# A change to a kernel

A Trainium2 kernel in raw Bass. Each change is traced through the code before it is run; then its result is given, and at the end why.

## The inputs

From the reference program:

~~~python
D_MODEL = 2048
BATCH = 1
SEQ = 256
DEPTH = 1
SGU_WIDTH = D_MODEL // 2
SGU_CHUNK = 128
SGU_GROUPS = 8
SGU_GROUP_DIM = SGU_WIDTH // SGU_GROUPS
HY_WIDTH = D_MODEL // 2
HY_ORDER = 2
HY_SHORT = 3
HY_EMB = 33
HY_BANDS = (HY_EMB - 1) // 2
HY_FILTER_HIDDEN = 64
HY_DIRS = 2
HY_DECAY_TARGET = 1e-2
HY_FAST_DECAY = 0.3
HY_SLOW_DECAY = 1.5
HY_FILTER_INIT_SCALE = 0.05
N_BRANCHES = 2
D_FF = 4 * D_MODEL
IN_WIDTH = 2 * SGU_WIDTH + (HY_ORDER + 1) * HY_WIDTH + N_BRANCHES * D_MODEL
N_MOD = 6
DEEPNORM_ALPHA = (2.0 * DEPTH) ** 0.25
DEEPNORM_BETA = (8.0 * DEPTH) ** -0.25
LN_EPS = 1e-5
DEPTH_2 = 2
PLE_DIM = 256
POOL_EXPAND = 2
E_POOL = POOL_EXPAND * D_MODEL
POOL_WINDOWS = (2, 4, 8, 16)
N_POOL_GROUPS = len(POOL_WINDOWS)
G_POOL = E_POOL // N_POOL_GROUPS
N_HEADS = D_MODEL // 128
Q_RANK = 512
KV_RANK = 512
NOPE_DIM = 128
ROPE_DIM = 64
V_DIM = 128
QK_DIM = NOPE_DIM + ROPE_DIM
E_MLA = N_HEADS * V_DIM
ROPE_THETA = 10000.0
Q_BLOCK = 128
NEG_INF = -1e30
def setup_inputs(seed=0):
    out = dict(first_inputs(seed))
    for name, value in second_inputs(seed + 1).items():
        if name != "x":
            out[name + "_2"] = value
    return out
def setup_inputs(seed=0):
    import zlib
    import numpy as np
    out = dict(_drawn_inputs(seed))
    spreads = {}
    factors = {'b_ada': 4.589,
     'b_in': 8.0,
     'sgu_ln_g': 8.0,
     'sgu_ln_b': 8.0,
     'sgu_b': 8.0,
     'hy_conv_b': 8.0,
     'hy_w1': 5.372,
     'hy_b1': 8.0,
     'hy_w2': 4.528,
     'hy_b2': 8.0,
     'hy_freq': 8.0,
     'hy_w3': 4.513,
     'b_o': 4.278,
     'b_m1': 8.0,
     'b_m2': 3.976,
     'post_norm_2': 2.74,
     'pool_scale_2': 3.306,
     'mla_q_norm_2': 5.577,
     'mla_kv_norm_2': 3.804,
     'ple_norm_2': 23.172}
    for name, (base, spread) in spreads.items():
        noise = np.random.default_rng([zlib.crc32(name.encode()), seed]).standard_normal(out[name].shape)
        drawn = base * np.exp(spread * noise) if base else spread * noise
        out[name] = __import__('jax').numpy.asarray(drawn.astype(out[name].dtype))
    for name, factor in factors.items():
        out[name] = (out[name] * factor).astype(out[name].dtype)
    return out
~~~

## The kernel

This version passes the check below. Parts that the changes do not touch are left out, as marked.

~~~python
from contextlib import ExitStack
import math
import numpy as np
import concourse.bass as bass
from concourse import mybir
from concourse.alu_op_type import AluOpType as ALU
F32 = mybir.dt.float32
F32R = mybir.dt.float32r
I32 = mybir.dt.int32
ACT = mybir.ActivationFunctionType
AX = mybir.AxisListType
ds = bass.ds
P = 128
S = 256
D = 2048
KT = D // P
W1 = D // 2
FF = 4 * D
CH = 512
# ... lines 20 to 38 left out
def tables():
# ... lines 40 to 49 left out
    deltas = np.abs(np.linspace(math.log(1e-2) / 1.5, math.log(1e-2) / 0.3, W1))[None, :]
    window = np.exp(-lin * deltas)
    pool = np.zeros((4, S, S))
    for j, width in enumerate((2, 4, 8, 16)):
# ... lines 54 to 59 left out
        "k_dft": dft.astype(f32), "k_feats": feats.astype(f32), "k_window": window.astype(f32),
        "k_pool": pool.astype(f32), "k_freq": freq.astype(f32), "k_ident": np.eye(P, dtype=f32),
    }
A2 = [("wwa", "wwa")] * 2
W2 = [("ww", "ww")] * 2
# ... lines 65 to 71 stand in the diff
    ("mla_in", 3, W2), ("k_pe", 1, [("w", "")]), ("w_uq", 1, [("w", "")] * 6), ("w_ukv", 1, [("w", "")] * 8),
    ("w_out", 2, W2), ("proj1", 1, [("ww", "")]), ("gate1", 2, W2),
]
class Stage:
    def __init__(self, kinds, first, rounds, chunks):
        self.first, self.rounds, self.chunks = first, rounds, chunks
        self.pattern = "".join(f + r for f, r in chunks)
        self.length = len(self.pattern)
        self.kinds = kinds
        self.size = UNIT
        assert rounds == 1 or self.length % SLOTS == 0
    def _line(self, of, i, at_least=False):
        values = [of(r) for r in range(self.rounds)]
        if isinstance(i, int):
            return values[i]
        slope = of(self.rounds - 1) - of(self.rounds - 2) if self.rounds > 1 else 0
        offset = max(v - slope * r for r, v in enumerate(values) if r)
        assert at_least or all(v == offset + slope * r for r, v in enumerate(values))
        return i * slope + offset
    def load(self, i, j):
        return self._line(lambda r: self.first + r * self.length + j, i)
    def before(self, kind, i, j):
        return self._line(lambda r: self.kinds[:self.first + r * self.length + j].count(kind), i)
    def slot(self, j):
# ... lines 96 to 101 left out
    def half(self, i, j):
        return self._line(lambda r: 2 * self.kinds[:self.first + r * self.length + j].count("w"), i)
    def half_slot(self, j, half):
        return (2 * self.kinds[:self.first + j].count("w") + half) % SLOTS
def stages():
    out, kinds = {}, "".join("".join(f + r for f, r in chunks) * n for _, n, chunks in STREAM)
    first = 0
    for name, rounds, chunks in STREAM:
# ... lines 110 to 113 left out
def rounds(eng, stage, body, last=False):
    n = stage.rounds
    end = n - 1 if last else n
    body(0)
    if end > 1:
        with eng.Fori(1, end) as i:
            body(i)
    if last and n > 1:
        body(n - 1)
def block_kernel(nc, a, out, upto=99, dump=None):
    ctx = ExitStack()
    ST = stages()
# ... lines 126 to 128 left out
    def at(name, kb, shape, dt=F32):
        return nc.alloc_sbuf_tensor_at(name, [P, *shape], dt, offset=16512 + int(kb * KB))
# ... lines 131 to 134 left out
    x_hi = at("x_hi", 80, [KT, S], F32R)
    x_lo = at("x_lo", 96, [KT, S], F32R)
    ya_hi = at("ya_hi", 64, [W1 // P, S], F32R)
    ya_lo = at("ya_lo", 72, [W1 // P, S], F32R)
# ... lines 139 to 152 left out
    vu = at("vu", 140, [2, 2, W1])
    sgu_g = at("sgu_g", 156, [W1])
    sgu_b = at("sgu_b", 160, [W1])
# ... lines 156 to 158 left out
    conv_w = at("conv_w", 172, [4, CH])
    spec = at("spec", 136, [4, CH])
    prod = at("prod", 144, [4, CH])
    part = at("part", 152, [2, CH])
    hy_v = [at(f"hy_v{i}", 156 + 12 * i, [2, CH]) for i in range(2)]
# ... lines 164 to 170 stand in the diff
    mix_b = at("mix_b", 160, [2, CH])
    normed = at("normed", 136, [2, D])
    bias_o = at("bias_o", 128, [D])
    ln_g = at("ln_g", 152, [D])
    ln_b = at("ln_b", 160, [D])
# ... lines 176 to 219 left out
    fm_b = at("fm_b", 203, [P])
    mod = at("mod", 203.5, [6, KT])
# ... lines 222 to 241 left out
    COL = dict(pool_scale=0, q_norm=32, kv_norm=36, sgu_b=40, c=48, ln1_g=64, ln1_b=80, b1=96, b2=97, freq=98)
    ps = ctx.enter_context(nc.psum_tensor("ps", [P, 8, CH], F32))
    fm_ps = [ps[:, 4 + 2 * g:6 + 2 * g, :].rearrange("p a (b s) -> p (a b) s", s=S) for g in range(2)]
# ... lines 245 to 252 left out
    half_used = sem("half_used")
# ... lines 254 to 256 left out
    ada_summed = sem("ada_summed")
    mod_ready = sem("mod_ready")
    pair_empty = sem("pair_empty")
    wide_empty = sem("wide_empty")
    fm_full = sem("fm_full")
    fm_empty = sem("fm_empty")
    fm_hi = sem("fm_hi")
    fm_lo = sem("fm_lo")
# ... lines 265 to 307 left out
    hy_prod = sem("hy_prod")
    hy_i = sem("hy_i")
    hy_gated = sem("hy_gated")
    gate_sig = sem("gate_sig")
    gate_stored = [sem(f"gate_stored{i}") for i in range(2)]
# ... lines 313 to 365 left out
    ADA_ACC = [0, 1, 1, 0, 1, 0]
    ADA_NTH = [1, 1, 2, 2, 3, 3]
    IN_COLS = ([W1, W1 + CH, 0, CH] + [2 * W1 + W1 * part_n + CH * b for b in range(2) for part_n in range(3)] +
               [5 * W1 + CH * n for n in range(8)])
    def chunk_end(st, i, c):
        pattern = "".join(f + r for f, r in st.chunks[:c + 1])
        return st.half(i, pattern.rindex("w")) + 2
    def end(st):
        return st.half(st.rounds - 1, st.length - 1) + 2
    def wait_apart(eng, semaphore, value):
        if not isinstance(value, int):
            eng.wait_ge(ones_set, 4)
        eng.wait_ge(semaphore, value)
    WIDE = ("w_o", "m2", "pool_out", "proj0", "gate0", "w_out", "proj1", "gate1")
    def wait_product(eng, st, t):
        if t == 0:
            eng.wait_ge(first_done, 1 + [ST[name] for name in WIDE].index(st))
        else:
            eng.wait_ge(half_used, end(st))
# ... lines 385 to 387 left out
    def _(sync):
        def load(st, i, j, src):
            slot = st.slot(j)
            kind = st.pattern[j]
            used_w, used_a = st.freed("w", i, j) * 2, st.freed("a", i, j)
            if not isinstance(used_w, int) or used_w > 0:
                wait_apart(sync, lo_split, used_w)
            if not isinstance(used_a, int) or used_a > 0:
                wait_apart(sync, ada_added, used_a)
            size = 1
            for n in src.shape[1:]:
                size *= n
            dst = raw[slot][:, 0:size]
            if len(src.shape) == 3:
                dst = dst.rearrange("p (k n) -> p k n", k=src.shape[1])
            sync.dma_start(dst, src).then_inc(raw_full[slot], 16)
        def by_chunk(w, q, col, kts=4, width=CH):
            return w.rearrange("(k p) n -> p k n", p=P)[:, kts * q:kts * (q + 1), ds(col, width)]
        def by_row(w, k):
            return w.rearrange("(k p) n -> p k n", p=P)[:, ds(k, 1), :]
        w_ada = a["w_ada"][0].rearrange("(k p) n -> p k n", p=P)
        def ada(n, block_n):
            col = ADA_COLS[block_n] * D
            return w_ada[:, ds(n, 1), col:col + D]
        def load_bias(n, col):
            slot = n % 2 if isinstance(n, int) else None
            if n >= 2:
                sync.wait_ge(pair_empty, n - 1)
            sync.dma_start(bias_bc[slot][:], a["b_in"][0, col:col + CH].partition_broadcast(P)) \
                .then_inc(bias_full[slot], 16)
        st = ST["ada"]
        for i in range(8):
            for j in range(4):
                load(st, i, j, ada(4 * (i % 4) + j, i // 4))
        w_in = a["w_in"][0]
        chunk = 0
        kk = 0
        for name in ("in_vu", "in_h", "in_h2", "in_g"):
            st = ST[name]
            for i in range(st.rounds):
                w = 0
                for j, kind in enumerate(st.pattern):
                    if kind == "a":
                        load(st, i, j, ada(kk % 16, 2 + kk // 16))
                        kk += 1
                        continue
                    load(st, i, j, by_chunk(w_in, w % 4, IN_COLS[chunk]))
                    if w % 4 == 2:
                        load_bias(chunk, IN_COLS[chunk])
                    w += 1
                    chunk += w % 4 == 0
        if upto < 2:
# ... lines 440 to 460 stand in the diff
            def body(i):
                w = b = 0
                for j, kind in enumerate(st.pattern):
                    if kind == "a":
                        load(st, i, j, ada(i * 4 + b, 5))
                        b += 1
                    else:
                        load(st, i, j, by_chunk(w_m1, w % 4, i * (2 * CH) + (before + w // 4) * CH))
                        w += 1
            if with_ada:
                for i in range(st.rounds):
                    body(i)
            else:
                rounds(sync, st, body)
        m1("m1a", 0, True)
        m1("m1b", 8, False)
        rows(ST["m2"], a["w_m2"][0])
# ... lines 478 to 480 left out
        def chunks(st, w, col):
# ... lines 482 to 486 left out
        st = ST["pool_g"]
        w_group = a["pool_w_group_2"][0].rearrange("g (k p) n -> p g k n", p=P)
        def pool_round(i):
            j = 0
            for c in range(2):
                for q in range(2):
                    src = w_group[:, ds(i, 1), 4 * q:4 * q + 4, c * CH:(c + 1) * CH].rearrange("p g k n -> p (g k) n")
# ... lines 494 to 505 left out
        st = ST["mla_in"]
# ... lines 507 to 528 left out
    def _(pool):
        steps = [0]
        def then(ins):
            steps[0] += 1
            ins.then_inc(g_step, 1)
            pool.wait_ge(g_step, steps[0])
# ... lines 535 to 539 left out
        def start_acc(b):
            buf = acc[ADA_ACC[b]]
            nc.gpsimd.memset(buf[:], 0.0).then_inc(acc_zeroed, 1)
            pool.wait_ge(acc_zeroed, b + 1)
            col = ADA_COLS[b] * D
            pool.dma_start(buf[0:1, :], a["b_ada"][:, col:col + D]).then_inc(acc_ready[ADA_ACC[b]], 16)
# ... lines 546 to 560 left out
        pool.wait_ge(mod_ready, 2)
# ... lines 562 to 578 left out
        pool.wait_ge(fm_full, 4)
        load_conv_w(0)
        for n in range(6):
            if n == 1:
                start_acc(3)
            pool.wait_ge(zh_stored[n % 2], 16 * (n // 2 + 1))
            col = IN_COLS[4 + n] - 2 * W1
# ... lines 586 to 595 stand in the diff
            pool.wait_ge(conv_w_in, 32 * (n + 1))
            pool.wait_ge(conv_loaded, 48 * (n + 1))
            w = [conv_w[:, j:j + 1, :].to_broadcast([P, 2, CH]) for j in range(4)]
            for j in range(3):
                ins = nc.gpsimd.tensor_tensor(conv_in[:, j], conv_in[:, j], w[j], ALU.mult)
            then(ins)
            then(nc.gpsimd.tensor_tensor(conv_in[:, 0], conv_in[:, 0], conv_in[:, 1], ALU.add))
            then(nc.gpsimd.tensor_tensor(conv_in[:, 0], conv_in[:, 0], conv_in[:, 2], ALU.add))
            if n:
                pool.wait_ge(conv_stored, 16 * n)
            nc.gpsimd.tensor_tensor(conv_out[:], conv_in[:, 0], w[3], ALU.add).then_inc(conv_done, 1)
            pool.wait_ge(conv_done, n + 1)
            pool.dma_start(conv_dram[n], conv_out[:].rearrange("p t n -> p (t n)")).then_inc(conv_stored, 16)
            if n < 5:
                load_conv_w(n + 1)
# ... lines 611 to 616 stand in the diff
            pool.wait_ge(hy_gated, n)
            load_skip(n)
            if n == 1:
                pool.wait_ge(conv_stored, 96)
                load_block(4, hy_x[0][:], hy_x_in[0])
            if n == 2:
# ... lines 623 to 644 stand in the diff
        pool.dma_start(ln_g[:], a["ln1_g"][0].partition_broadcast(P)).then_inc(ln_consts, 16)
        pool.dma_start(ln_b[:], a["ln1_b"][0].partition_broadcast(P)).then_inc(ln_consts, 16)
        def pre_add(bias, gate, ready):
            then(nc.gpsimd.tensor_tensor(bias[:], bias[:], gate[:], ALU.mult))
            for t in range(2):
                then(nc.gpsimd.tensor_scalar(res[:, t], res[:, t], ALPHA, 1.0, ALU.mult, ALU.mult))
                nc.gpsimd.tensor_tensor(res[:, t], res[:, t], bias[:], ALU.add).then_inc(pre_ready, 1)
        pool.wait_ge(mod_ready, 4)
# ... lines 653 to 656 left out
        pool.wait_ge(wide_empty, 2)
        start_acc(5)
        for t in range(2):
            pool.wait_ge(normed_ready, t + 1)
            then(nc.gpsimd.tensor_tensor(res[:, t], normed[:, t], ln_g[:], ALU.mult))
            nc.gpsimd.tensor_tensor(res[:, t], res[:, t], ln_b[:], ALU.add).then_inc(x1_ready, 1)
        pool.wait_ge(x1_ready, 2)
        pool.wait_ge(fm_lo, 16)
# ... lines 665 to 668 left out
        pool.wait_ge(fm_lo, 20)
# ... lines 670 to 673 left out
        pool.wait_ge(wide_empty, 4)
# ... lines 675 to 677 left out
        pool.wait_ge(fm_full, 44)
# ... lines 679 to 684 left out
        pool.wait_ge(half_used, ST["w_ukv"].half(0, 7) + 2)
        then(nc.gpsimd.memset(mask[:], 0.0))
        for b in (0, 2):
            nc.gpsimd.affine_select(out=mask[:, b], in_=mask[:, b], compare_op=ALU.is_ge, fill=NEG, base=0,
                                    pattern=[[-1, P]], channel_multiplier=1).then_inc(mask_ready, 1)
# ... lines 690 to 692 left out
        pool.wait_ge(fm_full, 67)
        pool.dma_start(post_g1[:], a["post_norm_2"][1].partition_broadcast(P)).then_inc(post_in[1], 16)
    @block.tensor
    def _(pe):
        mm = nc.tensor.matmul
        def products(st, i, j, half, kt, hi, lo, banks, first, last, tiles=(0, 1)):
            slot = st.half_slot(j, half)
            pe.wait_ge(lo_split, st.half(i, j) + half + 1)
            for c in range(2):
                wh, wl = (w[slot][:, c * CH:(c + 1) * CH] for w in (w_hi, w_lo))
                k = kt + c if isinstance(kt, int) else kt[0]
                start, stop = (first and c == 0, last and c == 1) if isinstance(kt, int) else (first, last)
                for t in tiles:
                    bank = banks(c, t)
                    xh, xl = (x[:, k, t * P:(t + 1) * P] for x in (hi, lo))
                    mm(bank, xh, wl, start=start, stop=False)
                    mm(bank, xh, wh, start=False, stop=False)
                    ins = mm(bank, xl, wh, start=False, stop=stop)
            if 1 in tiles:
                ins.then_inc(half_used, 1)
            elif last and half == 1:
                ins.then_inc(first_done, 1)
        def pair(m):
            return lambda c, t: ps[:, 2 * m + t, :]
        def wide(half):
            return lambda c, t: ps[:, 4 * t + 2 * half + c, :]
        def chunk(st, i, c, m, m_static, hi, lo, kts=KT):
            j = sum(len(f + r) for f, r in st.chunks[:c])
            if not isinstance(m, int) or m >= 2:
                pe.wait_ge(pair_empty, m - 1)
            kt = 0
            for kind in "".join(st.chunks[c]):
                if kind == "w":
                    for half in range(2):
                        products(st, i, j, half, kt, hi, lo, pair(m_static % 2), kt == 0, kt + 2 == kts)
                        kt += 2
                j += 1
        def turn(g, src, q, slot=None):
            slot = g % 2 if slot is None else slot
            if not isinstance(g, int) or g >= 2:
                pe.wait_ge(fm_empty, g - 1)
            for k in range(4):
                for t in range(2):
                    ins = nc.tensor.transpose(fm_ps[slot][:, k, t * P:(t + 1) * P],
                                              src[:, t, (4 * q + k) * P:(4 * q + k + 1) * P], ident[:])
            ins.then_inc(fm_full, 1)
        def wide_products(st, s, hi, lo, kts, jit=False, kt0=0):
            def body(i):
                j = 0
                for c, kinds in enumerate(st.chunks):
                    n = i * len(st.chunks) + c
                    if s is not None:
# ... lines 745 to 757 stand in the diff
            else:
                for i in range(st.rounds):
                    body(i)
        def turn_heads(g, q):
            pe.wait_ge(fm_empty, g - 1)
            for k in range(4):
                for t in range(2):
                    ins = nc.tensor.transpose(fm_ps[g % 2][:, k, t * P:(t + 1) * P],
                                              q_tm[:, t, 4 * q + k, 0:VD], ident[:])
            ins.then_inc(fm_full, 1)
# ... lines 768 to 806 left out
        def ada_sum(b, bank):
            pe.wait_ge(ada_added, 16 * (b + 1))
            for k in range(KT):
                ins = mm(ps[:, bank, k:k + 1], acc[ADA_ACC[b]][:, k * P:(k + 1) * P], ones[:, 0:1],
                         start=True, stop=True)
            ins.then_inc(ada_summed, 1)
# ... lines 813 to 818 left out
        def first_chunk(st, groups, kts=KT):
            for g in range(4):
                pe.wait_ge(fm_lo, groups + g + 1)
# ... lines 822 to 825 left out
        st = ST["in_vu"]
        pe.wait_ge(mod_ready, 2)
# ... lines 828 to 831 left out
        st = ST["in_h"]
# ... lines 833 to 841 left out
        st = ST["in_h2"]
        for c in range(2):
            chunk(st, 0, c, 8 + c, c, x_hi, x_lo)
        pe.wait_ge(sgu_out, 1)
        turn(4, vu[:, 1], 0)
        turn(5, vu[:, 1], 1)
        pe.wait_ge(fm_empty, 5)
        ada_sum(2, 4)
        def forward(n):
            b, o = n // 2, n % 2
            if n == 0:
                pe.wait_ge(mod_ready, 3)
                pe.wait_ge(fm_empty, 6)
            else:
# ... lines 856 to 863 stand in the diff
                        ins = mm(ps[:, 4 + 2 * m + f, :], dft[:, m, t, f * P:(f + 1) * P], hy_v[b][:, t, :],
                                 start=t == 0, stop=t == 1)
            ins.then_inc(hy_f, 1)
        def inverse(n):
            pe.wait_ge(hy_prod, n + 1)
# ... lines 869 to 874 left out
        st = ST["in_g"]
        for n in range(8):
            chunk(st, n // 2, n % 2, 10 + n, n, x_hi, x_lo)
            if n % 2 == 0:
# ... lines 879 to 898 stand in the diff
        pe.wait_ge(mix_ready, 4)
        turn(11, mixed[1], 0)
        pe.wait_ge(pair_empty, 26)
        pe.wait_ge(ada_added, 16 * 4)
# ... lines 903 to 918 stand in the diff
                    n = i * 2 + (before + c)
                    if isinstance(n, int) and n == 0:
                        first_chunk(st, 12)
                    else:
                        chunk(st, i, c, n + 26, c, x_hi, x_lo)
                    if not isinstance(n, int) or n > 0:
                        pe.wait_ge(pair_empty, n + 26)
                        turn(n + 15, ff_stage[1 - c], 0, slot=(1 + c) % 2)
            return body
        rounds(pe, st, m1_round(st, 0))
        rounds(pe, ST["m1b"], m1_round(ST["m1b"], 8))
        pe.wait_ge(pair_empty, 42)
        turn(31, ff_stage[1], 0)
# ... lines 932 to 934 left out
        ins.then_inc(ada_summed, 1)
        pe.wait_ge(g2_ready, 1)
        pe.wait_ge(fm_empty, 32)
# ... lines 938 to 943 left out
        st = ST["pool_u"]
        def pool_turn(g, n_group, c):
            pe.wait_ge(fm_empty, g - 1)
            slot = (g % 2) if isinstance(g, int) else c
# ... lines 948 to 954 left out
            ins.then_inc(fm_full, 1)
# ... lines 956 to 969 left out
        def pool_g_round(i):
            pe.wait_ge(fm_lo, i * 2 + 38)
# ... lines 972 to 985 left out
        pe.wait_ge(fm_empty, 51)
# ... lines 987 to 991 left out
        ins.then_inc(fm_full, 1)
        pe.wait_ge(pair_empty, 66)
        pe.wait_ge(fm_empty, 53)
        wide_products(ST["pool_out"], 45, x_hi, x_lo, E_POOL // P, jit=True)
        pe.wait_ge(wide_empty, 6)
        wide_products(ST["proj0"], None, p_hi, p_lo, 2)
        pe.wait_ge(wide_empty, 7)
# ... lines 999 to 1002 left out
        pe.wait_ge(fm_empty, 57)
# ... lines 1004 to 1006 left out
        pe.wait_ge(wide_empty, 9)
# ... lines 1008 to 1010 left out
        st = ST["mla_in"]
# ... lines 1012 to 1014 left out
        st = ST["k_pe"]
        pe.wait_ge(pair_empty, 71)
        for half in range(2):
            pe.wait_ge(lo_split, st.half(0, 0) + half + 1)
            slot = st.half_slot(0, half)
# ... lines 1020 to 1028 left out
            ins.then_inc(half_used, 1)
# ... lines 1030 to 1032 left out
        for name, which, kts, m in (("w_uq", 0, 6, 73), ("w_ukv", 1, 8, 79)):
            st = ST[name]
            pe.wait_ge(fm_lo, 62 + which)
# ... lines 1036 to 1083 left out
        pe.wait_ge(fm_empty, 63)
# ... lines 1085 to 1101 left out
        pe.wait_ge(fm_empty, 67)
        wide_products(ST["w_out"], 63, x_hi, x_lo, KT)
        pe.wait_ge(wide_empty, 11)
        wide_products(ST["proj1"], None, p_hi, p_lo, 2, kt0=2)
        pe.wait_ge(wide_empty, 12)
# ... lines 1107 to 1110 left out
        pe.wait_ge(fm_empty, 71)
        wide_products(ST["gate1"], 67, x_hi, x_lo, KT)
    @block.scalar
    def _(act):
        steps = [0]
        def then(ins):
            steps[0] += 1
            ins.then_inc(s_step, 1)
            act.wait_ge(s_step, steps[0])
        def round_unit(st, i, j):
            for half in range(2):
                h = st.half(i, j) + half
                if half == 0:
                    act.wait_ge(raw_full[st.slot(j)], st.landed(i, j))
                if not isinstance(h, int) or h >= SLOTS:
                    act.wait_ge(half_used, h - (SLOTS - 1))
# ... lines 1127 to 1129 left out
        def run(st, i, hook, before=None):
            j = 0
            if before and isinstance(i, int) and i == 0:
                before()
            for c, (front, rest) in enumerate(st.chunks):
                for n, kind in enumerate(front + rest):
                    if n == len(front):
                        hook(i, c)
                    if kind == "w":
                        round_unit(st, i, j)
                    j += 1
                if not rest:
                    hook(i, c)
        def no(i, c):
            pass
        def group(g, s, hi, read):
            group_read(g, s, read)
            group_round(g, s, hi)
        def group_read(g, s, read):
            y = y_fm[s % 2]
# ... lines 1150 to 1156 stand in the diff
                for k in range(4):
                    ins = read(k, y[:, k], ps_g[:, k])
            ins.then_inc(fm_empty, 1)
        def group_round(g, s, hi):
            act.wait_ge(fm_empty, g + 1)
            nc.scalar.copy(hi, y_fm[s % 2][:]).then_inc(fm_hi, 1)
# ... lines 1163 to 1169 left out
        def rows(name):
            return a[name].rearrange("a (k p) -> (a k) p", p=P)
        vectors = [
            (ident[:], a["k_ident"]), (rows_a[0:64, :], rows("b_m1")), (rows_a[64:96, :], rows("pre_norm_2")),
            (rows_a[96:128, :], rows("ple_norm_2")), (pos_i[0:2, :], rows("positions_2")),
            (rows_b[0:32, :], rows("pool_scale_2")), (rows_b[32:36, :], rows("mla_q_norm_2")),
# ... lines 1176 to 1189 left out
        for dst, src in vectors:
            act.dma_start(dst, src).then_inc(vectors_in, 16)
        for n, (dst, src) in enumerate(matrices):
            act.dma_start(dst, src).then_inc(hidden_in if n < 4 else matrices_in, 16)
        act.wait_ge(vectors_out, 1)
        nc.scalar.activation(sig_c[:], fm_b[:, COL["c"]:COL["c"] + KT], ACT.Sigmoid).then_inc(c_sig, 1)
# ... lines 1196 to 1213 left out
        act.wait_ge(mod_ready, 2)
# ... lines 1215 to 1220 left out
        st = ST["in_vu"]
# ... lines 1222 to 1237 left out
        st = ST["in_h"]
# ... lines 1239 to 1241 left out
        def gate(n):
            act.wait_ge(pair_empty, 10 + n + 1)
            nc.scalar.activation(gate_out[n % 2][:], gate_out[n % 2][:], ACT.Sigmoid).then_inc(gate_sig, 1)
            act.wait_ge(gate_sig, n + 1)
            act.dma_start(gate_dram[:, n * CH:(n + 1) * CH].rearrange("(t p) n -> p t n", p=P), gate_out[n % 2][:]) \
                .then_inc(gate_stored[n % 2], 16)
        def in_g(i, c):
# ... lines 1249 to 1251 left out
                for q in range(2):
                    group_read(4 + q, 4 + q, None)
            else:
                gate(n - 1)
            if n == 3:
# ... lines 1257 to 1275 stand in the diff
        run(st, 1, no)
        sums = [0]
        def root(t, src):
            sums[0] += 1
            nc.scalar.activation(normed[:, t], src, ACT.Square, accum_out=ss[:, t, 0:1]).then_inc(squares, 1)
# ... lines 1281 to 1295 left out
        def relu2(n, c):
            wait_apart(act, fm_full, n + 17)
# ... lines 1298 to 1300 left out
            ins.then_inc(fm_empty, 1)
            wait_apart(act, fm_empty, n + 17)
# ... lines 1303 to 1314 left out
        def jit(src, n, c):
            nc.scalar.copy(x_hi[:, 4 * c:4 * c + 4], src[:, ds(n * 4, 4)]).then_inc(fm_hi, 1)
# ... lines 1317 to 1327 left out
        def pool_copy(n, c):
            wait_apart(act, fm_full, n + 37)
            nc.scalar.copy(pooled[:, ds(n * 4, 4)], fm_ps[c]).then_inc(fm_empty, 1)
# ... lines 1331 to 1343 left out
        def pool_sigmoid(i, c):
            n = i * 2 + c
            act.wait_ge(half_used, chunk_end(ST["pool_g"], i, 2 * c + 1))
# ... lines 1347 to 1349 left out
        def pool_scaled(i, c):
            n = i * 2 + c
            act.wait_ge(fm_full, n + 45)
            wait_apart(act, fm_lo, i * 2 + 38)
# ... lines 1354 to 1356 left out
            ins.then_inc(fm_empty, 1)
        def pool_g_hook(i, c):
# ... lines 1359 to 1371 left out
            if c == 3 and not (isinstance(i, int) and i == 3):
                wait_apart(act, half_used, chunk_end(ST["pool_g"], i, 2))
# ... lines 1374 to 1403 left out
        def mla_sigmoid(n):
            act.wait_ge(half_used, chunk_end(ST["mla_in"], n // 2, n % 2))
# ... lines 1406 to 1488 left out
    def _(dve):
        steps = [0]
        tt, tsc, stt = nc.vector.tensor_tensor, nc.vector.tensor_scalar, nc.vector.scalar_tensor_tensor
        def then(ins):
            steps[0] += 1
            ins.then_inc(v_step, 1)
            dve.wait_ge(v_step, steps[0])
        def rest_unit(st, i, j):
            for half in range(2):
                dve.wait_ge(hi_split, st.half(i, j) + half + 1)
                n = st.size // 2
                slot = st.half_slot(j, half)
                tt(w_lo[slot][:, 0:n], raw[st.slot(j)][:, half * n:(half + 1) * n],
                   w_hi[slot][:, 0:n].bitcast(F32), ALU.subtract).then_inc(lo_split, 1)
        def add_ada(st, i, j, block_n, kk):
            dve.wait_ge(raw_full[st.slot(j)], st.landed(i, j))
# ... lines 1505 to 1510 left out
            stt(out=buf[:], in0=raw[st.slot(j)][:], scalar=cond[:, ds(kk, 1)], in1=buf[:], op0=ALU.mult,
                op1=ALU.add).then_inc(ada_added, 1)
        def run(st, i, hook, ada=None, before=None):
            j = n_a = 0
            if before and isinstance(i, int) and i == 0:
                before()
            for c, (front, rest) in enumerate(st.chunks):
                for n, kind in enumerate(front + rest):
                    if n == len(front):
                        hook(i, c)
                    if kind == "w":
                        rest_unit(st, i, j)
                    else:
                        block_n, kk = ada(i, n_a)
                        add_ada(st, i, j, block_n, kk)
                        n_a += 1
                    j += 1
                if not rest:
                    hook(i, c)
        def no(i, c):
            pass
        def group_rest(s, hi, lo):
            dve.wait_ge(fm_hi, s + 1)
            tt(lo, y_fm[s % 2][:], hi.bitcast(F32), ALU.subtract).then_inc(fm_lo, 1)
# ... lines 1535 to 1539 left out
        nc.vector.tensor_copy(fm_b[:], ps[:, 4, P:2 * P]).then_inc(vectors_out, 1)
# ... lines 1541 to 1555 left out
        def filters(it):
# ... lines 1557 to 1562 left out
            tt(h_bwd[:], ps[:, 6:8, :], win, ALU.mult).then_inc(filt_win, 1)
# ... lines 1564 to 1569 left out
        st = ST["ada"]
# ... lines 1571 to 1577 left out
        dve.wait_ge(ada_summed, 1)
        nc.vector.tensor_copy(mod[:, 0], ps[:, 0, 0:KT]).then_inc(mod_ready, 1)
        dve.wait_ge(ada_summed, 2)
        tsc(mod[:, 1], ps[:, 1, 0:KT], 1.0, None, ALU.add).then_inc(mod_ready, 1)
        for q in range(4):
            group_rest(q, x_hi[:, 4 * q:4 * q + 4, :], x_lo[:, 4 * q:4 * q + 4, :])
        def out_of_pair(st, i, c, m, out_):
            dve.wait_ge(half_used, chunk_end(st, i, c))
            dve.wait_ge(bias_full[m % 2], 16 * (m // 2 + 1))
            bias = bias_bc[m % 2][:].unsqueeze(1).to_broadcast([P, 2, CH])
            tt(out_, ps[:, 2 * (m % 2):2 * (m % 2) + 2, :], bias, ALU.add).then_inc(pair_empty, 1)
# ... lines 1589 to 1595 left out
        def gate_out_(n):
            if n >= 2:
                dve.wait_ge(gate_stored[n % 2], 16 * (n // 2))
            out_of_pair(ST["in_g"], n // 2, n % 2, 10 + n, gate_out[n % 2][:])
        st = ST["in_vu"]
# ... lines 1601 to 1608 left out
        def sgu_norm():
# ... lines 1610 to 1612 left out
            tsc(rstd[:, 0], mv[:, :, 1], LN_EPS, None, ALU.add).then_inc(var_ready, 1)
        def sgu_norm2():
# ... lines 1615 to 1617 left out
            for t in range(2):
# ... lines 1619 to 1621 left out
                tt(v, v, sgu_b[:], ALU.add).then_inc(vn_ready, 1)
# ... lines 1623 to 1632 left out
        st = ST["in_h"]
# ... lines 1634 to 1649 left out
        def multiply(n):
# ... lines 1651 to 1659 left out
            tt(o_im, o_im, part[:], ALU.add).then_inc(hy_prod, 1)
        def regate(n):
# ... lines 1662 to 1664 left out
            y = hy_v[n // 2][:]
            then(tt(y, y, skip[:].unsqueeze(1).to_broadcast([P, 2, CH]), ALU.mult))
            then(tt(y, y, ps[:, 4:6, :], ALU.add))
            tt(y, y, hy_x[n % 2][:], ALU.mult).then_inc(hy_gated, 1)
        def in_g(i, c):
            n = 2 * i + c
            if n == 0:
                zh_out_(5)
                dve.wait_ge(ada_summed, 3)
                nc.vector.tensor_copy(mod[:, 2], ps[:, 4, 0:KT]).then_inc(mod_ready, 1)
            else:
                gate_out_(n - 1)
            if n % 2:
                multiply(n // 2)
            elif n:
                regate(n // 2 - 1)
# ... lines 1681 to 1700 stand in the diff
                if i >= 2:
                    dve.wait_ge(fm_full, 8 + i - 1)
                tt(mixed[n][:], banks, gate_in[n][:, 0], ALU.mult).then_inc(pair_empty, 1)
            else:
# ... lines 1705 to 1719 stand in the diff
                mix_out(3, 1)
                group_rest(10, x_hi[:, 8:12, :], x_lo[:, 8:12, :])
# ... lines 1722 to 1733 stand in the diff
                wait_product(dve, st, t)
                tt(tmp[:, t], wide_bank(t), acc[0][:], ALU.mult).then_inc(wide_empty, 1)
                dve.wait_ge(wide_empty, n + t + 1)
                then(tt(res[:, t], res[:, t], tmp[:, t], ALU.add))
                for k in range(D // CH):
# ... lines 1739 to 1741 left out
        def normalized(n, t, to):
            dve.wait_ge(std_ready, n + t + 2)
            then(nc.vector.reciprocal(rstd[:, 1, t:t + 1], rstd[:, 0, t:t + 1]))
            return tsc(to, res[:, t], mv[:, t, 0:1], rstd[:, 1, t:t + 1], ALU.subtract, ALU.mult)
        def four_rests(g):
            for q in range(4):
                group_rest(g + q, x_hi[:, 4 * q:4 * q + 4, :], x_lo[:, 4 * q:4 * q + 4, :])
        def copy_pair(st, i, c, slot, to, free=None):
            dve.wait_ge(half_used, chunk_end(st, i, c))
            if free is not None:
                dve.wait_ge(fm_full, free)
            nc.vector.tensor_copy(to, ps[:, 2 * slot:2 * slot + 2, :]).then_inc(pair_empty, 1)
        def m1_out(st, i, c, n):
# ... lines 1755 to 1761 stand in the diff
                    m1_out(st, i, 0, i * 2 + base)
                elif not isinstance(i, int) or i:
                    m1_out(st, i - 1, 1, i * 2 + (base - 1))
                elif base:
                    m1_out(ST["m1a"], 3, 1, 7)
                else:
                    four_rests(12)
# ... lines 1769 to 1774 stand in the diff
                                             first_norm))
        rounds(dve, ST["m1b"], lambda i: run(ST["m1b"], i, m1_hook(ST["m1b"], 8)))
        def jit_rest(s, src, n, c):
            dve.wait_ge(fm_hi, n + (s + 1))
            tt(x_lo[:, 4 * c:4 * c + 4], src[:, ds(n * 4, 4)], x_hi[:, 4 * c:4 * c + 4].bitcast(F32),
               ALU.subtract).then_inc(fm_lo, 1)
        def m2_hook(i, c):
            if isinstance(i, int) and i == 0 and c == 0:
                m1_out(ST["m1b"], 3, 1, 15)
                jit_rest(16, ff, 0, 0)
                dve.wait_ge(ada_summed, 6)
# ... lines 1786 to 1788 left out
        rounds(dve, ST["m2"], lambda i: run(ST["m2"], i, m2_hook), last=True)
# ... lines 1790 to 1797 left out
        def norm_res():
            for t in range(2):
                tsc(normed[:, t], res[:, t], inv_rms(t), None, ALU.mult).then_inc(normed_ready, 1)
# ... lines 1801 to 1808 left out
        def second_norm():
            branch_out(ST["m2"], 2)
            dve.wait_ge(ln2_in, 32)
            for t in range(2):
                then(normalized(2, t, tmp[:, t]))
                then(tt(tmp[:, t], tmp[:, t], ln2_g[:], ALU.mult))
                tt(res[:, t], tmp[:, t], ln2_b[:], ALU.add).then_inc(res_ready, 1)
            norm_res()
        rounds(dve, ST["pool_u"], lambda i: run(ST["pool_u"], i, pool_u_hook, before=second_norm))
        def jit_group_rest(i):
            for c in range(2):
                dve.wait_ge(fm_hi, i * 2 + (37 + c))
                tt(g_lo[:, 4 * c:4 * c + 4], pooled[:, ds(i * 8 + 4 * c, 4)], g_hi[:, 4 * c:4 * c + 4].bitcast(F32),
                   ALU.subtract).then_inc(fm_lo, 1)
        def pool_product(i, c):
# ... lines 1824 to 1826 left out
            if not isinstance(n, int) or n >= 2:
                dve.wait_ge(fm_full, n + 43)
            tt(pool_stage[c][:], ps[:, 2:4, :], gate, ALU.mult).then_inc(pair_empty, 1)
            dve.wait_ge(pair_empty, i * 4 + (52 + 2 * c))
            tt(pool_stage[c][:], pool_stage[c][:], group_out[:], ALU.mult).then_inc(product_ready, 1)
        def pool_g_hook(i, c):
# ... lines 1833 to 1840 left out
            if c == 1:
                if first:
                    dve.wait_ge(fm_full, 44)
# ... lines 1844 to 1859 left out
        wide = [4]
        def wide_read(ins):
            wide[0] += 1
            ins.then_inc(wide_empty, 1)
# ... lines 1864 to 1867 left out
        def mixer_out(layer, gain, proj_st):
            mixer_scaled(layer, gain, 1)
            for t in range(2):
                dve.wait_ge(wide_empty, wide[0] - 1 + t)
                tt(res[:, t], res[:, t], tmp[:, t], ALU.add).then_inc(res_ready, 1)
# ... lines 1873 to 1875 left out
        def gate_out_wide(n):
            for t in range(2):
                dve.wait_ge(gate_read, n + t + 1)
                if t == 0:
                    dve.wait_ge(wide_empty, wide[0])
                wide_read(tt(proj[:, t], proj[:, t], tmp[:, t], ALU.mult))
                dve.wait_ge(wide_empty, wide[0])
                tt(res[:, t], res[:, t], proj[:, t], ALU.add).then_inc(res_ready, 1)
# ... lines 1884 to 1934 left out
        def w_uq_hook(i, c):
            if c == 0:
                dve.wait_ge(half_used, end(ST["k_pe"]))
# ... lines 1938 to 1943 left out
        def w_ukv_hook(i, c):
            if c == 0:
                latent_out(ST["w_uq"], 5, 78, q_flat)
                for slot in mla_gate_stored:
                    dve.wait_ge(slot, 32)
# ... lines 1949 to 1965 left out
        def head_scores(h):
# ... lines 1967 to 1974 left out
            tsc(sm_max[:, h % 4], sm_max[:, h % 4], -1.0, None, ALU.mult).then_inc(score_ready, 1)
# ... lines 1976 to 2021 left out
~~~

## The check

Each version is built for the chip and then run in the instruction-level simulator with its race detector on. The run must end, and the outputs must be finite and agree with the reference within bounds. A version can fail by a data race, a semaphore race, a deadlock, NaN or inf, wrong values, a read of memory that it has not written, or a refusal by the build. The simulator fills memory that was never written with NaN and refuses most reads of bytes that still belong to an earlier tile. The race detector takes semaphore waits and drains, with what follows from them, as order. Queue order serves between TensorE's matmuls and transposes, except in the row-tile case below; on another engine it does not order a compute instruction's write after an earlier compute instruction's read, whatever the distance. It also counts as data races, when nothing orders them, two engines on one PSUM bank and 32-partition quadrant, reads included; two matmuls from different row tiles of one tiling mode into one bank and quadrant; and two Pool instructions in which different Q7 cores both read or both write the same 16 partitions, the cores being counted from each operand's start partition. A wait on an engine's compute instruction covers its earlier compute instructions. Most reads of SBUF or PSUM bytes last written under another tensor's name are refused, padding included.

## Change 1, to the kernel above

~~~diff
--- before.py
+++ after.py
@@ -65,7 +65,7 @@
 STREAM = [
     ("ada", 8, [("aaaa", "")]),
     ("in_vu", 2, A2), ("in_h", 2, A2), ("in_h2", 1, W2), ("in_g", 4, A2),
-    ("mix", 4, [("wa", "wa")] * 2), ("w_o", 2, W2),
+    ("mix", 1, [("w", "wa")] * 8), ("w_o", 2, A2),
     ("m1a", 4, [("ww", "awwa")] * 2), ("m1b", 4, W2), ("m2", 8, W2),
     ("pool_u", 4, W2), ("pool_g", 4, [("w", "w"), ("ww", "ww")] * 2), ("pool_out", 4, W2),
     ("proj0", 1, [("ww", "")]), ("gate0", 2, W2),
@@ -164,7 +164,7 @@
     hy_x = [at(f"hy_x{i}", 160 + 4 * i, [2, CH]) for i in range(2)]
     yb_hi = at("yb_hi", 172, [W1 // P, S], F32R)
     yb_lo = at("yb_lo", 180, [W1 // P, S], F32R)
-    gate_out = [at(f"gate_out{i}", 120 + 4 * i, [2, CH]) for i in range(2)]
+    gate_out = [at(f"gate_out{i}", 180 + 4 * i, [2, CH]) for i in range(2)]
     skip = at("skip", 188, [CH])
     gate_in = [at(f"gate_in{i}", 136 + 8 * i, [2, 2, CH]) for i in range(2)]
     mixed = [at(f"mixed{i}", 152 + 4 * i, [2, CH]) for i in range(2)]
@@ -440,21 +440,27 @@
             dump(sync, env)
             return
         st = ST["mix"]
-        def mix_round(i):
-            w = b = 0
+        w = b = 0
+        for j, kind in enumerate(st.pattern):
+            if kind == "a":
+                load(st, 0, j, ada(b, 4))
+                b += 1
+            else:
+                src = a["w_branch_a"][0] if w % 4 < 2 else a["w_branch_b"][0]
+                load(st, 0, j, by_chunk(src, w % 2, w // 4 * CH))
+                w += 1
+        def rows(st, w):
+            rounds(sync, st, lambda i: [load(st, i, j, by_row(w, i * st.length + j)) for j in range(st.length)])
+        st = ST["w_o"]
+        w = 0
+        for i in range(2):
             for j, kind in enumerate(st.pattern):
                 if kind == "a":
-                    load(st, i, j, ada(i * 4 + b, 4))
+                    load(st, i, j, ada(b, 4))
                     b += 1
                 else:
-                    src = a["w_branch_a"][0] if w < 2 else a["w_branch_b"][0]
-                    load(st, i, j, by_chunk(src, w % 2, i * CH))
+                    load(st, i, j, by_row(a["w_o"][0], w))
                     w += 1
-        for i in range(4):
-            mix_round(i)
-        def rows(st, w):
-            rounds(sync, st, lambda i: [load(st, i, j, by_row(w, i * st.length + j)) for j in range(st.length)])
-        rows(ST["w_o"], a["w_o"][0])
         w_m1 = a["w_m1"][0]
         def m1(name, before, with_ada):
             st = ST[name]
@@ -586,10 +592,11 @@
             for j in range(3):
                 pool.dma_start(conv_in[:, j], zh_dram[j:j + S, col:col + CH].rearrange("(t p) n -> p t n", p=P)) \
                     .then_inc(conv_loaded, 16)
-            if n == 4:
+            if n == 3:
                 pool.wait_ge(vn_ready, 2)
                 load_block(0, hy_v[0][:], hy_v_in)
                 load_block(1, hy_x[0][:], hy_x_in[0])
+            if n == 4:
                 pool.wait_ge(fm_full, 6)
                 load_spec(0)
                 load_skip(0)
@@ -611,6 +618,8 @@
             if n == 4:
                 load_block(2, hy_x[1][:], hy_x_in[1])
         load_block(3, hy_v[1][:], hy_v_in)
+        pool.wait_ge(mod_ready, 3)
+        start_acc(4)
         for n in range(1, 4):
             pool.wait_ge(hy_prod, n)
             load_spec(n)
@@ -623,22 +632,21 @@
                 load_block(5, hy_x[1][:], hy_x_in[1])
         if upto < 2:
             return
-        pool.wait_ge(hy_gated, 4)
-        pool.wait_ge(fm_full, 8)
         for i in range(4):
             if i >= 2:
                 pool.wait_ge(mix_ready, i - 1)
-            if i == 0:
+            if i < 2:
+                pool.wait_ge(hy_prod if i == 0 else hy_gated, 4)
+                pool.wait_ge(gate_stored[i], 48)
+            if i == 2:
                 for g in range(2):
                     pool.wait_ge(gate_stored[g], 64)
             for g in range(2):
                 pool.dma_start(gate_in[i % 2][:, g],
                                gate_dram[:, g * D + i * CH:g * D + (i + 1) * CH].rearrange("(t p) n -> p t n", p=P)) \
                     .then_inc(gate_loaded[i % 2], 16)
-            if i == 0:
-                start_acc(4)
         pool.dma_start(bias_o[:], a["b_o"][0].partition_broadcast(P)).then_inc(bias_o_in, 16)
-        pool.wait_ge(half_used, ST["mix"].half(3, 7) )
+        pool.wait_ge(half_used, end(ST["mix"]))
         pool.dma_start(res[:], a["x"][0].rearrange("(t p) n -> p t n", p=P)).then_inc(x_again, 16)
         pool.wait_ge(fm_full, 12)
         pool.wait_ge(mix_ready, 4)
@@ -745,13 +753,15 @@
                         pe.wait_ge(fm_lo, n + s + 1)
                     ends = isinstance(i, int) and i == st.rounds - 1 and c == len(st.chunks) - 1
                     kinds = "".join(kinds)
-                    for q, tiles in ([(q, (0, 1)) for q in range(len(kinds) - 2 * ends)] +
-                                     [(len(kinds) - 2 + q, (t,)) for t in range(2) for q in range(2 * ends)]):
+                    loads = [q for q, kind in enumerate(kinds) if kind == "w"]
+                    whole = len(loads) - 2 * ends
+                    for q, tiles in ([(q, (0, 1)) for q in range(whole)] +
+                                     [(q, (t,)) for t in range(2) for q in range(whole, len(loads))]):
                         kt = 4 * (c % 2) + q if jit else kt0 + 4 * n + q
                         for half in range(2):
-                            products(st, i, j + q, half, [kt], hi, lo, wide(half),
+                            products(st, i, j + loads[q], half, [kt], hi, lo, wide(half),
                                      isinstance(i, int) and i == 0 and j + q == 0,
-                                     ends and q == len(kinds) - 1, tiles)
+                                     ends and q == len(loads) - 1, tiles)
                     j += len(kinds)
             if jit:
                 rounds(pe, st, body, last=True)
@@ -856,8 +866,6 @@
                 pe.wait_ge(hy_gated, n)
             if o == 0:
                 pe.wait_ge(hy_v_in, 16 * (b + 1))
-            if n == 2:
-                pe.wait_ge(fm_empty, 7)
             for m in range(2):
                 for f in range(2):
                     for t in range(2):
@@ -879,20 +887,18 @@
                 forward(n // 2)
             else:
                 inverse(n // 2)
-            if n == 3:
-                pe.wait_ge(hy_gated, 2)
-                turn(6, hy_v[0], 0)
-        pe.wait_ge(hy_gated, 4)
-        turn(7, hy_v[1], 0)
+        turn(6, hy_v[0], 0, slot=1)
         if upto < 2:
             return
         st = ST["mix"]
-        pe.wait_ge(fm_lo, 8)
-        def mix_round(i):
-            chunk(st, i, 0, i * 2 + 18, 0, ya_hi, ya_lo, W1 // P)
-            chunk(st, i, 1, i * 2 + 19, 1, yb_hi, yb_lo, W1 // P)
+        pe.wait_ge(fm_lo, 6)
         for i in range(4):
-            mix_round(i)
+            chunk(st, 0, 2 * i, i * 2 + 18, 0, ya_hi, ya_lo, W1 // P)
+            if i == 0:
+                pe.wait_ge(hy_gated, 4)
+                turn(7, hy_v[1], 0, slot=0)
+                pe.wait_ge(fm_lo, 8)
+            chunk(st, 0, 2 * i + 1, i * 2 + 19, 1, yb_hi, yb_lo, W1 // P)
             if i:
                 pe.wait_ge(mix_ready, i)
                 turn(8 + i - 1, mixed[(i - 1) % 2], 0)
@@ -903,16 +909,17 @@
         for n in range(4):
             ins = mm(ps[:, n, :], ones_m[:], acc[0][:, n * CH:(n + 1) * CH], start=True, stop=True)
         ins.then_inc(ada_summed, 1)
-        pe.wait_ge(fm_empty, 11)
-        ada_sum(4, 4)
         st = ST["w_o"]
-        pe.wait_ge(mod_ready, 5)
+        pe.wait_ge(mod_ready, 4)
         pe.wait_ge(fm_empty, 12)
         wide_products(st, 8, x_hi, x_lo, KT)
+        pe.wait_ge(wide_empty, 1)
+        ada_sum(4, 3)
         pe.wait_ge(normed_ready, 2)
         for q in range(4):
             turn(12 + q, normed, q)
         st = ST["m1a"]
+        pe.wait_ge(mod_ready, 5)
         def m1_round(st, before):
             def body(i):
                 for c in range(2):
@@ -1150,7 +1157,7 @@
             act.wait_ge(fm_full, g + 1)
             if s >= 2:
                 act.wait_ge(fm_lo, s - 1)
-            ps_g = fm_ps[g % 2]
+            ps_g = fm_ps[1 - g % 2 if g in (6, 7) else g % 2]
             if read is None:
                 ins = nc.scalar.copy(y[:], ps_g)
             else:
@@ -1257,19 +1264,19 @@
                 act.wait_ge(conv_stored, 96)
                 for q in range(2):
                     group_round(4 + q, 4 + q, ya_hi[:, 4 * q:4 * q + 4, :])
-            if n == 5:
-                group(6, 6, yb_hi[:, 0:4, :], None)
         st = ST["in_g"]
         for i in range(4):
             run(st, i, in_g)
         gate(7)
-        group(7, 7, yb_hi[:, 4:8, :], None)
         if upto < 2:
             return
-        st = ST["mix"]
-        for i in range(4):
-            run(st, i, lambda i, c: group(8 + i - 2, 8 + i - 2, x_hi[:, 4 * (i - 2):4 * (i - 1), :], None)
-                if c == 0 and i >= 2 else None)
+        def mix_hook(_, c):
+            if c < 2:
+                group(6 + c, 6 + c, yb_hi[:, 4 * c:4 * c + 4, :], None)
+            elif c % 2 == 0 and c >= 4:
+                i = c // 2 - 2
+                group(8 + i, 8 + i, x_hi[:, 4 * i:4 * i + 4, :], None)
+        run(ST["mix"], 0, mix_hook)
         st = ST["w_o"]
         run(st, 0, lambda i, c: [group(g, g, x_hi[:, 4 * (g - 8):4 * (g - 7), :], None) for g in (10, 11)]
             if c == 0 else None)
@@ -1681,20 +1688,17 @@
             if n == 3:
                 for q in range(2):
                     group_rest(4 + q, ya_hi[:, 4 * q:4 * q + 4, :], ya_lo[:, 4 * q:4 * q + 4, :])
-            if n == 5:
-                group_rest(6, yb_hi[:, 0:4, :], yb_lo[:, 0:4, :])
         st = ST["in_g"]
         for i in range(4):
             run(st, i, in_g, lambda i, n: (3, 4 * i + n))
         gate_out_(7)
         regate(3)
-        group_rest(7, yb_hi[:, 4:8, :], yb_lo[:, 4:8, :])
         if upto < 2:
             return
         st = ST["mix"]
         def mix_out(i, branch):
             n = i % 2
-            dve.wait_ge(half_used, chunk_end(ST["mix"], i, branch))
+            dve.wait_ge(half_used, chunk_end(ST["mix"], 0, 2 * i + branch))
             banks = ps[:, 2 * branch:2 * branch + 2, :]
             if branch == 0:
                 dve.wait_ge(gate_loaded[n], 32 * (i // 2 + 1))
@@ -1705,15 +1709,18 @@
                 tt(mix_b[:], banks, gate_in[n][:, 1], ALU.mult).then_inc(pair_empty, 1)
                 dve.wait_ge(pair_empty, 18 + 2 * i + 2)
                 tt(mixed[n][:], mixed[n][:], mix_b[:], ALU.add).then_inc(mix_ready, 1)
-        def mix_hook(i, c):
+        def mix_hook(_, n):
+            i, c = n // 2, n % 2
+            if n < 2:
+                dve.wait_ge(gate_stored[n], 64)
+                group_rest(6 + n, yb_hi[:, 4 * n:4 * n + 4, :], yb_lo[:, 4 * n:4 * n + 4, :])
             if c == 1:
                 mix_out(i, 0)
             elif i:
                 mix_out(i - 1, 1)
                 if i >= 2:
                     group_rest(8 + i - 2, x_hi[:, 4 * (i - 2):4 * (i - 1), :], x_lo[:, 4 * (i - 2):4 * (i - 1), :])
-        for i in range(4):
-            run(st, i, mix_hook, lambda i, n: (4, 4 * i + n))
+        run(ST["mix"], 0, mix_hook, lambda i, n: (4, n))
         def w_o_hook(i, c):
             n = 2 * i + c
             if n == 0:
@@ -1722,12 +1729,6 @@
                 group_rest(11, x_hi[:, 12:16, :], x_lo[:, 12:16, :])
                 dve.wait_ge(ada_summed, 4)
                 nc.vector.tensor_copy(acc[0][:], wide_bank(0)).then_inc(mod_ready, 1)
-                dve.wait_ge(ada_summed, 5)
-                tsc(mod[:, 3], ps[:, 4, 0:KT], 1.0, None, ALU.add).then_inc(mod_ready, 1)
-                dve.wait_ge(mod_ready, 5)
-                tt(mod[:, 4], mod[:, 3], fm_b[:, COL["ln1_g"]:COL["ln1_g"] + KT], ALU.mult)
-                then(tt(mod[:, 5], mod[:, 3], fm_b[:, COL["ln1_b"]:COL["ln1_b"] + KT], ALU.mult))
-                then(tt(mod[:, 5], mod[:, 5], mod[:, 2], ALU.add))
         def branch_out(st, n):
             dve.wait_ge(pre_ready, n + 2)
             for t in range(2):
@@ -1755,7 +1756,7 @@
             copy_pair(st, i, c, c, ff_stage[c][:], n + 15 if not isinstance(n, int) or n >= 2 else None)
         st = ST["w_o"]
         for i in range(2):
-            run(st, i, w_o_hook)
+            run(st, i, w_o_hook, lambda i, n: (4, 8 + 4 * i + n))
         def m1_hook(st, base):
             def hook(i, c):
                 if c:
@@ -1769,6 +1770,12 @@
             return hook
         def first_norm():
             branch_out(ST["w_o"], 0)
+            dve.wait_ge(ada_summed, 5)
+            tsc(mod[:, 3], ps[:, 3, 0:KT], 1.0, None, ALU.add).then_inc(mod_ready, 1)
+            dve.wait_ge(mod_ready, 5)
+            tt(mod[:, 4], mod[:, 3], fm_b[:, COL["ln1_g"]:COL["ln1_g"] + KT], ALU.mult)
+            then(tt(mod[:, 5], mod[:, 3], fm_b[:, COL["ln1_b"]:COL["ln1_b"] + KT], ALU.mult))
+            then(tt(mod[:, 5], mod[:, 5], mod[:, 2], ALU.add))
             for t in range(2):
                 normalized(0, t, normed[:, t]).then_inc(normed_ready, 1)
         rounds(dve, ST["m1a"], lambda i: run(ST["m1a"], i, m1_hook(ST["m1a"], 0), lambda i, n: (5, i * 4 + n),
~~~

### Trace

1. Hunks in order.
- STREAM: `mix` becomes one round of 8 chunks ("w","wa"), 8 ada loads; `w_o` takes A2, 8 ada loads.
- `gate_out` moves from 120/124 KiB to 180/184 KiB.
- Sync: flat `mix` loop, `w_o` loop with ada block 4 rows 8..15.
- Pool: `hy_v[0]`, `hy_x[0]` loads move to n == 3; `start_acc(4)` moves up behind `mod_ready` 3; `gate_in` load waits change; `res` reload waits `end(ST["mix"])`.
- PE `wide_products`: skips "a" kinds through `loads`.
- PE: `fm_empty` 7 wait dropped; turn 6 after `in_g` on slot 1 (banks 6:8), turn 7 inside mix on slot 0 (banks 4:6); `ada_sum(4, 3)` after `w_o`; `mod_ready` 5 before `m1a`.
- ACT: slots swapped for g = 6, 7; groups 6, 7 move into `mix_hook`.
- DVE: `group_rest` 6, 7 move into `mix_hook` behind `gate_stored` 64; `mod[:, 3:6]` moves into `first_norm`, reading bank 3.

2. Stream counts. The mix pattern is "wwa" × 8 = 24 loads, 16 w, 8 a, one round, so the assert holds. `w_o` has length 12, like the other A2 stages. Sync: w = 0..15 gives source a for w % 4 < 2, column `w // 4 * CH` = 0..1536. PE chunk 2i holds w = 4i, 4i+1 (branch a), chunk 2i+1 branch b. Ada rows: sync b = 0..7, then 8..15; DVE `(4, n)` and `(4, 8 + 4 * i + n)` give the same 0..15. `end(mix)` takes `half(0, 23)`, which counts all 16 w because j = 23 is an "a": first + 32 + 2. `chunk_end` of the last chunk is first + 30 + 2. So Pool now waits for two halves of `w_o`. Those need `mod_ready` 4 and `fm_empty` 12 only, and `res` is first needed in `pre_add`; no cycle in the printed lines. `end(w_o)` overshoots by 2 in the same way ("wwawwawwawwa" ends in "a"), which step 8 follows.

3. `gate_out` at 180 and 184 KiB, 4 KiB each. It overlaps `yb_lo` (180..188) and `hy_x`/`skip` not at all (`skip` starts at 188). `hy_v[1]` sits at 168..172. `yb_lo[:, 0:4]` is 180..184, written by `group_rest(6)` after `gate_stored[0]` 64, that is all four stores of slot 0 (n = 0, 2, 4, 6). `yb_lo[:, 4:8]` follows `gate_stored[1]` 64. Closed. The placement of `conv_in` and `conv_out` is left out. `yb_hi` at 172..180 overlaps `conv_w`; ACT writes it after its `conv_stored` 96 wait.

4. `gate_in` loads. For i = 0, g = 0 reads columns 0:512 (gate n = 0, slot 0) and g = 1 reads 2048:2560 (n = 4, slot 0, third store): 48 on `gate_stored[0]`. For i = 1, n = 1 and 5 on slot 1: 48. Can the store of n = 6 fill the count of 48? It is issued only after DVE `gate_out_(6)` waited `gate_stored[0]` 48, so 48 means three full stores. However the fourth store's increments are not ordered with the Pool wait; the value 48 is still passed by one fixed increment. `gate_in[0]` (136..144) overlaps `spec`, last read by `multiply(3)`: `hy_prod` 4. `gate_in[1]` (144..152) overlaps `prod`, read by `inverse(3)`, covered through `hy_gated` 4.

5. Turn 6 writes banks 6:8 straight after `inverse(3)`, waiting only `fm_empty` 5. `forward(3)` wrote banks 4..7, read by `multiply(3)`; `inverse(3)` waits `hy_prod` 4, so those reads are done. `regate` reads `ps[:, 4:6]`, other banks. `hy_v[0]` is final after `regate(1)`, covered by `forward(2)`'s `hy_gated` 2. Turn 7 writes 4:6 after `hy_gated` 4. Turn 8 uses slot 0 with `fm_empty` 7, which covers only group 6; group 7's read of slot 0 is covered by the earlier `pe.wait_ge(fm_lo, 8)`. Turn 9 on slot 1 waits 8. Closed.

6. Mix progress. ACT: w0, group 6, w1, w2, group 7. DVE: rest w0, hook 0, rest w1, add a, rest w2, hook 1: `group_rest(7)` needs turn 7, which follows PE chunk 0 (w0, w1 split) and `hy_gated` 4; both precede. `w2` rounding needs free half slots: h = 4, 5 need `half_used` h − SLOTS + 1, met by chunk 0. PE's `fm_lo` 8 then comes from hook 1. `mix_out(0, 0)` writes `mixed[0]` at 152..156 over `part`, same engine, earlier. `mixed[1]` at 156..160 overlaps `hy_v[0]`, read by turn 6, long covered by `fm_hi`. `mix_b` at 160 overlaps `hy_x[0]`, finished. No cycle.

7. `start_acc(4)` zeroes `acc[1]` after `mod_ready` 3, which follows `ada_summed` 3 (`ada_sum(2)` read `acc[1]`). Order of `acc_zeroed` stays 3, 4, 5.

8. The tail of `w_o`. `wait_product(dve, st, 1)` waits `half_used` ≥ `end(st)`. With H0 the halves before `w_o`, `end` = `half(1, 11) + 2`. `half(1, 11)` counts w in `kinds[:first + 23]`: 8 in round 0, and "wwawwawwaww" holds 8, so 16 w, H0 + 32, plus 2 is H0 + 34. With W2 the last load was a w: 15 counted, H0 + 30 + 2 = H0 + 32, the true total. PE's `wide_products` increments `half_used` once per half with tile 1: 16 × 2 = 32, ending at H0 + 32. The two missing increments come only from the first `m1a` products.

9. Can PE reach them? After `wide_products`: `wide_empty` 1 is met by `branch_out` t = 0 (`first_done`). `ada_sum(4, 3)` runs (`ada_added` 80, all adds done in DVE's `w_o` run). Then `pe.wait_ge(normed_ready, 2)`. `normed_ready` comes from `first_norm` after `branch_out(ST["w_o"], 0)`, whose t = 1 trip calls `wait_product(dve, st, t)` and blocks on H0 + 34. PE holds at H0 + 32 waiting `normed_ready` 2; DVE waits for H0 + 34. `end` is printed and is not in the diff. This cycle holds on every schedule.

10. Anything earlier? `products(..., j + loads[q])` with kt = 4n + q: four w per chunk, kt 0..15; start flag at j + q == 0 is right. For the last chunk, `whole` = 2, and q = 2, 3 run per tile; `first_done` fires at q = 3, half 1. `ada_sum(4, 3)` writes bank 3 after `wide_empty` 1, the read of banks 0:4; DVE reads it after `ada_summed` 5. The `res` reload at mix end + 2 arrives once `w_o` starts; `pre_ready` 2 follows. No race shows before the block.

11. Weighing. The overshoot of `end(ST["w_o"])` by two, caused by the pattern ending in "a", gives a certain cycle between DVE's `half_used` wait and PE's `normed_ready` 2 wait. An earlier race at `gate_out`'s new address against the omitted conv buffers remains possible but is not shown by printed lines. The run should hang at the end of `w_o`.

Verdict before the run: it deadlocks (chance of passing: 4 in 100).

### Result

The version deadlocked.

~~~text
DeadlockException: Deadlock detected!
simulate(): machine quiescent with 18 timeline(s) still parked — deadlock:
  core 0 I-12881: parked on SemWait { wait: SyncWait { sync_type: semaphore, id: 148, ant_name: Some("var_ready"), wait_mode: sem_ge_imm, wait_value: Some(3), wait_reg: None }, receive_overhead_ns: 8 }
  core 0 I-16326: parked on SemWait { wait: SyncWait { sync_type: semaphore, id: 107, ant_name: Some("half_used"), wait_mode: sem_ge_imm, wait_value: Some(210), wait_reg: None }, receive_overhead_ns: 7 }
  core 0 I-2146: parked on SemWait { wait: SyncWait { sync_type: semaphore, id: 115, ant_name: Some("wide_empty"), wait_mode: sem_ge_imm, wait_value: Some(2), wait_reg: None }, receive_overhead_ns: 35 }
[cut]
~~~

## Trying a fix

Steps 8 and 9 found this. H0 is 176, so H0 + 34 is the message's `half_used` 210, while PE stops at 208. Pool's `wide_empty` 2 waits behind DVE, as likely does `var_ready` 3; the rest is cut. `end` must count only through the last "w".

~~~diff
--- before.py
+++ after.py
@@ -372,5 +372,5 @@
         return st.half(i, pattern.rindex("w")) + 2
     def end(st):
-        return st.half(st.rounds - 1, st.length - 1) + 2
+        return st.half(st.rounds - 1, st.pattern.rindex("w")) + 2
     def wait_apart(eng, semaphore, value):
         if not isinstance(value, int):
~~~

For `w_o` the wait becomes 174 + 2 + 32 = 208, which PE reaches before `normed_ready` 2. Stages ending in "w" keep their values. `end(ST["mix"])` becomes 176, all of the mix products and the value the old `res` wait had. `ada_sum(4, 3)` and the `mod` writes look ordered. The remaining risk is a race that the hang hid, above all `gate_out` at 180 KiB against left-out convolution buffers; a pass is still likelier. Chance of passing: 77 in 100.

The patched version passed the check.

The run confirms that counting through the last "w" ends the hang. The patch cures the fault and gives up no overlap or part of the change; it was not run on a chip. The `gate_out` risk was a guess at left-out lines. `m1a` also ends in "a", but no printed line calls `end` for it.

## Why change 1 failed

The code's own count decides: two increments per "w", none per "a". `end(st)` added 2 to the count before the last load, which is right where that load is a "w". `W2` ended so, and that protected `wait_product` in the passing kernel; `A2` ends in "a".

A chip would hang too (not run): the Trainium skill's page "Debugging Trainium Hangs" names unsatisfiable semaphore waits as a cause of hangs.

The trace in hindsight. Steps 8 and 9 decided it, and both hold.

Step 2, "need `mod_ready` 4 and `fm_empty` 12 only", is false: those products also wait `fm_lo` 9 and `lo_split`. Step 6 closes `mixed[0]` over `part` with "same engine, earlier", which orders no write after a read on VectorE; the order comes from `gate_loaded` 32, behind Pool's `hy_prod` 4.

Step 5 rested on left-out lines of `multiply` and `inverse`, step 6 on the unprinted `SLOTS`. The patched version keeps `gate_out` at 180 and the 48 waits, so the doubts of steps 3, 4 and 11 raise nothing in the simulator. For step 4, the fourth store's increments are ordered after the increments that the wait for 48 counts, which is enough for such a wait. The `mix` overshoot did not block.

To carry over. When a change alters a stage's load pattern, recompute every helper that turns a position in the pattern into a semaphore value, unchanged helpers included. Compare each value with the count the producer reaches before its next blocking wait.
